# Rebalancing the PEER routing and gate-building phase across ScalarE, GpSimd and VectorE, with an extra hand-over point around the softmax exponential

A Trainium2 kernel in Tile, reviewed for correctness before it was run.

## The reference

~~~python
import jax, jax.numpy as jnp
from jax import lax
import numpy as np
D_MODEL = 2048
BATCH = 1
SEQ = 512
DEPTH = 1
CHUNK = 64
FOX_HEADS = 8
FOX_HEAD_DIM = 128
FOX_WIDTH = FOX_HEADS * FOX_HEAD_DIM
QUERY_BLOCK = 128
RWKV_HEADS = 16
RWKV_HEAD_DIM = 64
RWKV_WIDTH = RWKV_HEADS * RWKV_HEAD_DIM
W_LORA = 96
A_LORA = 96
G_LORA = 256
D_MIX = FOX_WIDTH + RWKV_WIDTH
FOX_COLS = 4 * FOX_WIDTH + FOX_HEADS
RWKV_COLS = 3 * RWKV_WIDTH + W_LORA + A_LORA + G_LORA
IN_COLS = FOX_COLS + RWKV_COLS
PEER_HEADS = 8
PEER_NKEYS = 128
PEER_N_EXPERTS = PEER_NKEYS * PEER_NKEYS
PEER_DK = 256
PEER_DK_HALF = PEER_DK // 2
PEER_TOPK = 16
PEER_TOKEN_BLOCK = 128
NORM_EPS = 1e-6
GN_EPS = 64e-5
kernel_name = "hybrid_fox_rwkv7_peer_block"
def rms_norm(x, w):
    xf = x.astype(jnp.float32)
    y = xf * lax.rsqrt(jnp.mean(xf * xf, axis=-1, keepdims=True) + NORM_EPS)
    return (y * w.astype(jnp.float32)).astype(x.dtype)
def fox_mixer(cols, q_norm_w, k_norm_w, f_bias):
    B, S, _ = cols.shape
    q, k, v, gate = [cols[..., i * FOX_WIDTH:(i + 1) * FOX_WIDTH] for i in range(4)]
    f_logit = cols[..., 4 * FOX_WIDTH:] + f_bias
    heads = lambda t: t.reshape(B, S, FOX_HEADS, FOX_HEAD_DIM).transpose(0, 2, 1, 3)
    q = rms_norm(heads(q), q_norm_w)
    k = rms_norm(heads(k), k_norm_w)
    v = heads(v)
    log_f = jax.nn.log_sigmoid(f_logit.astype(jnp.float32)).transpose(0, 2, 1)
    cum = jnp.cumsum(log_f, axis=-1)
    scale = FOX_HEAD_DIM ** -0.5
    outs = []
    for i in range(S // QUERY_BLOCK):
        lo, hi = i * QUERY_BLOCK, (i + 1) * QUERY_BLOCK
        s = jnp.einsum('bhqd,bhkd->bhqk', q[:, :, lo:hi], k[:, :, :hi]).astype(jnp.float32) * scale
        s = s + (cum[:, :, lo:hi, None] - cum[:, :, None, :hi])
        causal = jnp.arange(lo, hi)[:, None] >= jnp.arange(hi)[None, :]
        p = jax.nn.softmax(jnp.where(causal, s, -jnp.inf), axis=-1)
        outs.append(jnp.einsum('bhqk,bhkd->bhqd', p.astype(v.dtype), v[:, :, :hi]))
    o = jnp.concatenate(outs, axis=2).transpose(0, 2, 1, 3).reshape(B, S, FOX_WIDTH)
    return o * jax.nn.sigmoid(gate)
def rwkv7_recurrence(r, w, k, v, a, b):
    B, S, H, N = r.shape
    to_chunks = lambda t: t.astype(jnp.float32).transpose(1, 0, 2, 3).reshape(S // CHUNK, CHUNK, B, H, N)
    def step(state, inp):
        r_t, w_t, k_t, v_t, a_t, b_t = inp
        sa = jnp.einsum('bhij,bhj->bhi', state, a_t)
        state = state * w_t[:, :, None, :] + sa[..., None] * b_t[:, :, None, :] + v_t[..., None] * k_t[:, :, None, :]
        return state, jnp.einsum('bhij,bhj->bhi', state, r_t)
    def chunk_step(state, chunk_inp):
        return lax.scan(step, state, chunk_inp)
    state0 = jnp.zeros((B, H, N, N), jnp.float32)
    _, y = lax.scan(chunk_step, state0, tuple(to_chunks(t) for t in (r, w, k, v, a, b)))
    return y.reshape(S, B, H, N).transpose(1, 0, 2, 3)
def rwkv7_mixer(cols, mu, w0, w_up, a0, a_up, g_up, k_k, k_a, r_k, ln_w, ln_b):
    B, S, _ = cols.shape
    prev = jnp.pad(cols, ((0, 0), (1, 0), (0, 0)))[:, :-1]
    cols = cols + (prev - cols) * mu
    W = RWKV_WIDTH
    r, k, v = cols[..., :W], cols[..., W:2 * W], cols[..., 2 * W:3 * W]
    wd = cols[..., 3 * W:3 * W + W_LORA]
    ad = cols[..., 3 * W + W_LORA:3 * W + W_LORA + A_LORA]
    gd = cols[..., 3 * W + W_LORA + A_LORA:]
    w_raw = -jax.nn.softplus(-(w0 + jnp.tanh(wd) @ w_up).astype(jnp.float32)) - 0.5
    decay = jnp.exp(-jnp.exp(w_raw))
    a = jax.nn.sigmoid((a0 + ad @ a_up).astype(jnp.float32))
    g = jax.nn.sigmoid(gd) @ g_up
    heads = lambda t: t.reshape(B, S, RWKV_HEADS, RWKV_HEAD_DIM)
    kk = heads((k * k_k).astype(jnp.float32))
    kk = kk / jnp.maximum(jnp.sqrt(jnp.sum(kk * kk, axis=-1, keepdims=True)), 1e-12)
    k = k * (1 + (a - 1) * k_a).astype(k.dtype)
    r_h, k_h, v_h, a_h = heads(r), heads(k), heads(v), heads(a)
    y = rwkv7_recurrence(r_h, heads(decay), k_h, v_h, -kk, kk * a_h)
    mean = jnp.mean(y, axis=-1, keepdims=True)
    var = jnp.mean(jnp.square(y - mean), axis=-1, keepdims=True)
    y = ((y - mean) * lax.rsqrt(var + GN_EPS)).reshape(B, S, W)
    y = (y * ln_w.astype(jnp.float32) + ln_b.astype(jnp.float32)).astype(cols.dtype)
    bonus = jnp.sum(r_h * k_h * r_k, axis=-1, keepdims=True) * v_h
    y = y + bonus.reshape(B, S, W)
    return y * g
def peer_route(h, w_query, sub_keys):
    T = h.shape[0]
    q = (h @ w_query).reshape(T, PEER_HEADS, 2, PEER_DK_HALF).astype(jnp.float32)
    s = jnp.einsum('thpd,hpkd->thpk', q, sub_keys.astype(jnp.float32))
    top_s, top_i = lax.top_k(s, PEER_TOPK)
    cand_s = (top_s[:, :, 0, :, None] + top_s[:, :, 1, None, :]).reshape(T, PEER_HEADS, PEER_TOPK * PEER_TOPK)
    cand_i = (top_i[:, :, 0, :, None] * PEER_NKEYS + top_i[:, :, 1, None, :]).reshape(T, PEER_HEADS, PEER_TOPK * PEER_TOPK)
    best_s, best_pos = lax.top_k(cand_s, PEER_TOPK)
    experts = jnp.take_along_axis(cand_i, best_pos, axis=-1)
    gates = jax.nn.softmax(best_s, axis=-1)
    return experts.reshape(T, PEER_HEADS * PEER_TOPK), gates.reshape(T, PEER_HEADS * PEER_TOPK)
def peer_experts(h, experts, gates, u, v):
    T, D = h.shape
    E = experts.shape[-1]
    nb = T // PEER_TOKEN_BLOCK
    def block(args):
        hb, eb, gb = args
        act = jax.nn.gelu(jnp.einsum('ted,td->te', u[eb], hb), approximate=False)
        return jnp.einsum('te,ted->td', (gb * act).astype(v.dtype), v[eb])
    out = lax.map(block, (h.reshape(nb, PEER_TOKEN_BLOCK, D),
                          experts.reshape(nb, PEER_TOKEN_BLOCK, E),
                          gates.reshape(nb, PEER_TOKEN_BLOCK, E)))
    return out.reshape(T, D)
def hybrid_layer(x, c, w_ada, b_ada, norm_mix_w, w_in, fox_q_norm_w, fox_k_norm_w, fox_f_bias,
                 rwkv_mu, rwkv_w0, rwkv_w_up, rwkv_a0, rwkv_a_up, rwkv_g_up, rwkv_k_k, rwkv_k_a,
                 rwkv_r_k, rwkv_ln_w, rwkv_ln_b, w_out, norm_ffn_w, peer_w_query, peer_sub_keys,
                 peer_u, peer_v):
    B, S, D = x.shape
    mod = jax.nn.silu(c) @ w_ada + b_ada
    sh1, sc1, g1, sh2, sc2, g2 = jnp.split(mod, 6, axis=-1)
    h = rms_norm(x, norm_mix_w) * (1 + sc1[:, None]) + sh1[:, None]
    proj = h @ w_in
    y_fox = fox_mixer(proj[..., :FOX_COLS], fox_q_norm_w, fox_k_norm_w, fox_f_bias)
    y_rwkv = rwkv7_mixer(proj[..., FOX_COLS:], rwkv_mu, rwkv_w0, rwkv_w_up, rwkv_a0, rwkv_a_up,
                         rwkv_g_up, rwkv_k_k, rwkv_k_a, rwkv_r_k, rwkv_ln_w, rwkv_ln_b)
    mix = jnp.concatenate([y_fox, y_rwkv], axis=-1) @ w_out
    x = x + g1[:, None] * mix
    h2 = rms_norm(x, norm_ffn_w) * (1 + sc2[:, None]) + sh2[:, None]
    tok = h2.reshape(B * S, D)
    experts, gates = peer_route(tok, peer_w_query, peer_sub_keys)
    ffn = peer_experts(tok, experts, gates, peer_u, peer_v).reshape(B, S, D)
    return x + g2[:, None] * ffn
def setup_inputs(seed: int = 0) -> dict:
    key = jax.random.key(seed)
    ks = jax.random.split(key, 28)
    n = lambda k, shape, s: jax.random.normal(k, shape, jnp.float32) * s
    L = DEPTH
    return {
        "x": n(ks[0], (BATCH, SEQ, D_MODEL), 1.0),
        "c": n(ks[1], (BATCH, D_MODEL), 1.0),
        "w_ada": n(ks[2], (L, D_MODEL, 6 * D_MODEL), D_MODEL ** -0.5),
        "b_ada": n(ks[3], (L, 6 * D_MODEL), 0.02),
        "norm_mix_w": 1.0 + n(ks[4], (L, D_MODEL), 0.02),
        "w_in": n(ks[5], (L, D_MODEL, IN_COLS), D_MODEL ** -0.5),
        "fox_q_norm_w": 1.0 + n(ks[6], (L, FOX_HEAD_DIM), 0.02),
        "fox_k_norm_w": 1.0 + n(ks[7], (L, FOX_HEAD_DIM), 0.02),
        "fox_f_bias": jax.random.uniform(ks[8], (L, FOX_HEADS), jnp.float32, 2.0, 5.0),
        "rwkv_mu": jax.random.uniform(ks[9], (L, RWKV_COLS), jnp.float32, 0.0, 1.0),
        "rwkv_w0": jax.random.uniform(ks[10], (L, RWKV_WIDTH), jnp.float32, -5.0, 1.0),
        "rwkv_w_up": n(ks[11], (L, W_LORA, RWKV_WIDTH), W_LORA ** -0.5),
        "rwkv_a0": n(ks[12], (L, RWKV_WIDTH), 0.1),
        "rwkv_a_up": n(ks[13], (L, A_LORA, RWKV_WIDTH), A_LORA ** -0.5),
        "rwkv_g_up": n(ks[14], (L, G_LORA, RWKV_WIDTH), G_LORA ** -0.5),
        "rwkv_k_k": 0.85 + n(ks[15], (L, RWKV_WIDTH), 0.05),
        "rwkv_k_a": 1.0 + n(ks[16], (L, RWKV_WIDTH), 0.05),
        "rwkv_r_k": n(ks[17], (L, RWKV_HEADS, RWKV_HEAD_DIM), 0.1),
        "rwkv_ln_w": 1.0 + n(ks[18], (L, RWKV_WIDTH), 0.02),
        "rwkv_ln_b": n(ks[19], (L, RWKV_WIDTH), 0.02),
        "w_out": n(ks[20], (L, D_MIX, D_MODEL), D_MIX ** -0.5),
        "norm_ffn_w": 1.0 + n(ks[21], (L, D_MODEL), 0.02),
        "peer_w_query": n(ks[22], (L, D_MODEL, PEER_HEADS * PEER_DK), D_MODEL ** -0.5),
        "peer_sub_keys": n(ks[23], (L, PEER_HEADS, 2, PEER_NKEYS, PEER_DK_HALF), PEER_DK_HALF ** -0.5),
        "peer_u": n(ks[24], (L, PEER_N_EXPERTS, D_MODEL), D_MODEL ** -0.5),
        "peer_v": n(ks[25], (L, PEER_N_EXPERTS, D_MODEL), PEER_HEADS ** -0.5),
    }
def reference(x, c, w_ada, b_ada, norm_mix_w, w_in, fox_q_norm_w, fox_k_norm_w, fox_f_bias,
              rwkv_mu, rwkv_w0, rwkv_w_up, rwkv_a0, rwkv_a_up, rwkv_g_up, rwkv_k_k, rwkv_k_a,
              rwkv_r_k, rwkv_ln_w, rwkv_ln_b, w_out, norm_ffn_w, peer_w_query, peer_sub_keys,
              peer_u, peer_v):
    for l in range(DEPTH):
        x = hybrid_layer(x, c, w_ada[l], b_ada[l], norm_mix_w[l], w_in[l], fox_q_norm_w[l],
                         fox_k_norm_w[l], fox_f_bias[l], rwkv_mu[l], rwkv_w0[l], rwkv_w_up[l],
                         rwkv_a0[l], rwkv_a_up[l], rwkv_g_up[l], rwkv_k_k[l], rwkv_k_a[l],
                         rwkv_r_k[l], rwkv_ln_w[l], rwkv_ln_b[l], w_out[l], norm_ffn_w[l],
                         peer_w_query[l], peer_sub_keys[l], peer_u[l], peer_v[l])
    return x
_drawn_inputs = setup_inputs
def setup_inputs(seed=0):
    import zlib
    import numpy as np
    out = dict(_drawn_inputs(seed))
    spreads = {}
    factors = {'norm_mix_w': 3.672,
     'fox_q_norm_w': 8.0,
     'fox_k_norm_w': 8.0,
     'rwkv_a0': 3.43,
     'rwkv_ln_w': 45.944,
     'rwkv_ln_b': 41.776,
     'norm_ffn_w': 21.767,
     'rwkv_k_k': 5.896}
    for name, (base, spread) in spreads.items():
        noise = np.random.default_rng([zlib.crc32(name.encode()), seed]).standard_normal(out[name].shape)
        drawn = base * np.exp(spread * noise) if base else spread * noise
        out[name] = __import__('jax').numpy.asarray(drawn.astype(out[name].dtype))
    for name, factor in factors.items():
        out[name] = (out[name] * factor).astype(out[name].dtype)
    return out
~~~

## The kernel before

This version passed the check below.

Parts that the change does not touch are left out, as marked.

~~~python
from contextlib import ExitStack
import concourse.bass as bass
import concourse.tile as tile
from concourse import mybir
from concourse.masks import make_identity
from concourse._compat import with_exitstack
F32 = mybir.dt.float32
F32R = mybir.dt.float32r
U32 = mybir.dt.uint32
I32 = mybir.dt.int32
AF = mybir.ActivationFunctionType
ALU = mybir.AluOpType
AX = mybir.AxisListType
PSUM = bass.MemoryType.PSUM
DRAM = bass.MemoryType.DRAM
P = 128
T = 512
D = 2048
NK = D // P
NFB = 8
CH = 32
NT = T // P
PRE = 3
NW = 23
EXP_M05 = 0.6065306597126334
@with_exitstack
def block_kernel(ctx: ExitStack, tc: tile.TileContext, I: dict, O: dict, dbg=None):
    nc = tc.nc
    dbg = dbg or {}
    V, S, G, PE = nc.vector, nc.scalar, nc.gpsimd, nc.tensor
    const = ctx.enter_context(tc.tile_pool(name="const", bufs=1))
    dram = ctx.enter_context(tc.tile_pool(name="dram", bufs=1, space=DRAM))
    ident = const.tile([P, P], F32, name="ident")
    make_identity(nc, ident)
    ones = const.tile([P, P], F32, name="ones")
    G.memset(ones, 1.0)
    cvals = const.tile([P, 4], F32, name="cvals")
    V.memset(cvals[:, 0:1], 1e-6)
    V.memset(cvals[:, 1:2], 64e-5)
    V.memset(cvals[:, 2:3], 1.0)
    V.memset(cvals[:, 3:4], 0.0)
    eps_rms, eps_gn = cvals[:, 0:1], cvals[:, 1:2]
    mhalf = const.tile([P, NT], F32, name="mhalf")
    G.memset(mhalf, -0.5)
    mod = const.tile([P, 6, NK], F32, name="mod")
    nw = const.tile([P, 2, NK], F32, name="nw")
    nc.sync.dma_start(nw, I["nw"])
    c16 = const.tile([P, NK], F32, name="c16")
    nc.sync.dma_start(c16, I["c16"])
    ba = const.tile([P, 96], F32, name="ba")
    nc.sync.dma_start(ba, I["bada"])
    mus = const.tile([P, 28], F32, name="mus")
    nc.sync.dma_start(mus, I["mu"])
    rwp = const.tile([P, 8, 8], F32, name="rwp")
    nc.sync.dma_start(rwp, I["rwp"])
    foxp = const.tile([P, 4], F32, name="foxp")
    nc.sync.dma_start(foxp, I["foxp"])
    ymix_d = dram.tile([NK, P, T], F32, name="ymix_d")
    x1_d = dram.tile([NK, P, T], F32, name="x1_d")
    bigp = ExitStack()
    p_h = bigp.enter_context(tc.tile_pool(name="p_h", bufs=1))
    hh = p_h.tile([P, NK, T], F32R, name="hh")
    hl = p_h.tile([P, NK, T], F32R, name="hl")
    p_w = bigp.enter_context(tc.tile_pool(name="p_w", bufs=1))
    adp = ExitStack()
    p_ad = adp.enter_context(tc.tile_pool(name="p_ad", bufs=1, side="right"))
    ps_pj = bigp.enter_context(tc.tile_pool(name="ps_pj", bufs=2, space=PSUM, reuse_waits="tile"))
    ps = bigp.enter_context(tc.tile_pool(name="psx", bufs=4, space=PSUM, reuse_waits="tile"))
    psc = bigp.enter_context(tc.tile_pool(name="psc", bufs=1, space=PSUM, reuse_waits="tile"))
    def bank(name):
        return ps.tile([P, T], F32, tag="g", name=name)
    def pbank(tag, name):
        return psc.tile([P, T], F32, tag=tag, name=name)
    def pjbank(name):
        return ps_pj.tile([P, T], F32, tag="pj", name=name)
    HK = NK // 2
    more = []
    def load_w(src, tag):
        strm.n_raw += 1
        pool, t_, b_ = (more[0], "raw+", 2) if more and strm.n_raw % 5 < 2 else (p_w, "raw", 3)
        raw = pool.tile([P, HK, P], F32, tag=t_, name=tag + "raw", bufs=b_)
        nc.sync.dma_start(raw, src)
        return raw, tag
    def split_raw(raw, tag):
        wh = p_w.tile([P, HK, P], F32R, tag="wh", name=tag + "h", bufs=3)
        wl = p_w.tile([P, HK, P], F32R, tag="wl", name=tag + "l", bufs=3)
        S.copy(wh, raw)
        eng = G if tag[:4] == "win0" or tag[:2] == "wq" else V
        eng.tensor_tensor(wl, raw, wh.bitcast(F32), op=ALU.subtract)
        return wh, wl
# ... lines 91 to 94 left out
    class Stream:
        SPLIT = 3
# ... lines 97 to 141 left out
    class Clock:
        def __init__(self):
            self.now, self.gens, self.n, self.v = 0.0, [], 0, 0.0
        def dve(self, cost):
            self.v = max(self.v, self.now) + cost
            return self.v - self.now
# ... lines 148 to 150 left out
        def run(self, filler):
            live = True
            while live or self.gens:
                due = [g for g in self.gens if g[0] <= self.now]
                if due:
                    g = min(due, key=lambda g: g[1:3])
                    r = next(g[3], None)
                    if r is None:
                        self.gens.remove(g)
                    else:
                        self.now += r[0]
                        g[0] = self.now + r[1]
                elif live:
                    r = next(filler, None)
                    if r is None:
                        live = False
                    else:
                        self.now += r[0]
                else:
                    self.now = min(g[0] for g in self.gens)
    def table_set(name):
# ... lines 172 to 175 left out
    class Norm:
# ... lines 177 to 182 left out
        def rstd(self):
            rc = self.pool.tile([P, 2, NT], F32, name=self.tag + "rc")
# ... lines 185 to 187 left out
            dg = self.pool.tile([P, NT, P], F32, name=self.tag + "dg")
# ... lines 189 to 195 left out
    NE = P
    ND = 320
    HB = T - P - ND
    TG = 32
    NTG = ND // TG
    GG = 4
    GB = 8
    NG = NE // GB
    NB = 11
    LAST = 5
# ... lines 206 to 226 left out
    with ExitStack() as x0:
        x0.enter_context(tc.manual_schedule(engines={mybir.EngineType.DVE, mybir.EngineType.PE}))
        p0 = x0.enter_context(tc.tile_pool(name="ph0", bufs=1, reuse_waits="tile"))
        KD, WB = 8, 12
        sg = p0.tile([P, NK], F32, name="sg")
# ... lines 232 to 235 left out
        c32 = p0.tile([P, NK - KD, 32], F32, name="c32")
        V.tensor_scalar(c32, c16[:, KD:, None].to_broadcast([P, NK - KD, 32]), 1.0 / 32, None, op0=ALU.mult)
        xt = p0.tile([P, NK, T], F32, name="xt")
        def ada_load(jj):
            w = []
            for a in range(8):
                w.append(p0.tile([P, 2, T], F32, tag="wada", name=f"wada{jj}{a}", bufs=WB))
                nc.sync.dma_start(w[-1], I["wada"][jj, :, a * 2:(a + 1) * 2, :])
            return w
        def ada_part(jj, w, acc):
# ... lines 246 to 251 left out
            for k in range(KD):
                a, wk = acc[k % 2], w[k // 2][:, k % 2, :]
                if k < 2:
                    V.tensor_scalar(a, wk, c16[:, k:k + 1], None, op0=ALU.mult)
                else:
                    V.scalar_tensor_tensor(a, wk, c16[:, k:k + 1], a, op0=ALU.mult, op1=ALU.add)
                if k == KD - 2:
# ... lines 259 to 275 left out
        def first_h(k):
            wm = p0.tile([P, 1], F32, tag="wm", name=f"wm{k}", bufs=2)
            V.scalar_tensor_tensor(wm, mod[:, 1, k:k + 1], 1.0, nw[:, 0, k:k + 1], op0=ALU.add, op1=ALU.mult)
            xn = xt[:, k, :]
            V.tensor_mul(xn, xn, rs)
            S.activation(xn, xn, AF.Identity, bias=mod[:, 0, k:k + 1], scale=wm)
            S.copy(hh[:, k, :], xn)
            G.tensor_tensor(hl[:, k, :], xn, hh[:, k, :].bitcast(F32), op=ALU.subtract)
# ... lines 284 to 290 left out
        accs = lambda jj: [p0.tile([P, T], F32, tag=f"acc{i}", name=f"acc{jj}{i}", bufs=2) for i in range(2)]
        norm = Norm(p0, "n1")
        xs = [p0.tile([P, T], F32, tag=f"acc{i}", name=f"n1x{i}", bufs=2) for i in range(2)]
        for k in range(NK):
            x = xs[k] if k < 2 else p0.tile([P, T], F32, tag="prd", name=f"n1sq{k}", bufs=3)
# ... lines 296 to 308 left out
        rs = p0.tile([P, T], F32, name="rs")
        S.copy(rs, drain(half))
        first += [pbank("pw", "wR02ps")] + [bank(f"wL{i}ps") for i in range(4)]
        for jj in range(8):
# ... lines 313 to 316 left out
            if jj < 7:
                acc = accs(jj + 1)
                part = ada_part(jj + 1, w[jj + 1], acc)
                for _ in range(PRE if jj else 0):
                    next(part)
            ada_mod(jj)
# ... lines 323 to 327 left out
    def ada_late(pool, pace):
        steps = [(n, a) for n in range(32, 96, 2) for a in range(0, NK, 2)]
        def load(n, a):
            w = pool.tile([P, 2, 2 * P], F32, tag="ada", name=f"wadl{n}_{a}", bufs=2)
# ... lines 332 to 334 left out
        for i, (n, a) in enumerate(steps):
            nxt = load(*steps[i + 1]) if i + 1 < len(steps) else None
            if a == 0:
                acc = pool.tile([P, 2 * P], F32, tag="adacc", name=f"accl{n}", bufs=2)
            for k in range(2):
                if a + k == 0:
                    V.tensor_scalar(acc, w[:, 0, :], c16[:, 0:1], None, op0=ALU.mult)
                else:
                    V.scalar_tensor_tensor(acc, w[:, k, :], c16[:, a + k:a + k + 1], acc, op0=ALU.mult, op1=ALU.add)
            yield 0.0, pace
# ... lines 345 to 353 left out
    def ada_sum(n, acc):
        psa = (bank(f"psa{n}") if done["h"] else pbank("pu", f"psa{n}"))[:, 0:2]
        for j in range(2):
            PE.matmul(psa[:, j:j + 1], acc[:, j * P:(j + 1) * P], ones[:, 0:1], start=True, stop=True)
        V.tensor_tensor(mod[:, n // NK, n % NK:n % NK + 2], psa, ba[:, n:n + 2], op=ALU.add)
        done["ada"] = n + 2
    with ExitStack() as mx:
        pc = mx.enter_context(tc.tile_pool(name="pc", bufs=1))
        p1 = mx.enter_context(tc.tile_pool(name="p1", bufs=1, reuse_waits="tile"))
        bones = pc.tile([P, P], F32R, name="bones")
        cen = pc.tile([P, P], F32R, name="cen")
        mask = pc.tile([P, 2, P], F32, name="mask")
# ... lines 366 to 371 left out
        rmask = pc.tile([P, T], F32, name="rmask")
        V.memset(rmask, 1.0)
        V.memset(rmask.rearrange("p (c s) -> p c s", s=CH)[:, :, 0:1], 0.0)
        zid = pc.tile([P, CH, 8], F32, name="zid")
        G.memset(zid, 0.0)
        for q in range(4):
            zs = zid[q * 32:(q + 1) * 32, q * 8:q * 8 + 8, :]
            G.memset(zs, 1.0)
            G.affine_select(zs, zs, pattern=[[1, 8], [-1, 8]], compare_op=ALU.is_equal, fill=0.0, base=0,
                            channel_multiplier=0)
        st = [pc.tile([P, P], F32, name=f"st{i}") for i in range(2)]
        for x in st:
            G.memset(x, 0.0)
        zb = pc.tile([P, 2, NT, P], F32, name="zb")
        G.memset(zb, 0.0)
        omu = pc.tile([P, 28], F32, name="omu")
        V.tensor_scalar(omu, mus, -1.0, 1.0, op0=ALU.mult, op1=ALU.add)
        rwc = pc.tile([P, NFB], F32, name="rwc")
        V.tensor_scalar(rwc, rwp[:, :, 3], -1.0, 1.0, op0=ALU.mult, op1=ALU.add)
        V.tensor_mul(foxp[:, 3:4], foxp[:, 0:1], foxp[:, 1:2])
        md = dram.tile([2, 32, CH, CH], F32, name="md")
        zd = dram.tile([2, 32, CH, CH], F32, name="zd")
        ncum_d = dram.tile([8, T], F32, name="ncum_d")
        def shift(psrc, dst, bi, np_=P):
            tmp = p1.tile([P, T], F32, tag="w", name=f"sh{bi}", bufs=NW)
            V.memset(tmp[:, 0:1], 0.0)
            S.activation(tmp[:np_, 1:T], psrc[:np_, 0:T - 1], AF.Copy, scale=mus[:np_, bi:bi + 1])
            V.scalar_tensor_tensor(dst[:np_], psrc[:np_], omu[:np_, bi:bi + 1], tmp[:np_], op0=ALU.mult, op1=ALU.add)
        tw = pc.tile([P, T], F32, name="tw")
        adz = pc.tile([P, T], F32, name="adz")
        sgd = pc.tile([P, 2, T], F32, name="sgd")
        def t2(name):
            return p1.tile([P, T], F32, tag="w", name=name, bufs=NW)
# ... lines 405 to 419 left out
        def lora_post(i, pj):
            if i == 0:
# ... lines 422 to 426 left out
                V.scalar_tensor_tensor(f1, f0, -1.0, f0, op0=ALU.mult, op1=ALU.max)
                S.activation(f1, f1, AF.Exp, scale=-1.0)
                V.tensor_scalar(f2, f1, 1.0, None, op0=ALU.add)
                S.activation(f3, f2, AF.Ln)
# ... lines 431 to 439 left out
            elif i == 1:
                shift(pj, adz, 1, 96)
            else:
                gz = t2(f"gz{i}")
                shift(pj, gz, i)
                S.activation(sgd[:, i - 2, :], gz, AF.Sigmoid)
        ready, placed = set(), set()
        def emit(k, y):
            if "ymix" in dbg:
                nc.sync.dma_start(dbg["ymix"][k], y)
            if done["h"]:
                split_h(k, y)
                placed.add(k)
            else:
                nc.sync.dma_start(ymix_d[k], y)
                ready.add(k)
# ... lines 456 to 465 left out
        def rwkv(fb, r, k, v):
            n = str(fb)
            par = lambda i: rwp[:, fb, i:i + 1]
            up = p1.tile([P, 4, P], F32, tag="up", name="up" + n, bufs=2)
# ... lines 470 to 473 left out
            PE.matmul(b0, up[:96, 0, :], tw[:96], start=True, stop=True)
            S.activation(sg, b0, AF.Sigmoid, bias=par(0))
            b0 = bank("ba" + n)
            PE.matmul(b0, up[:96, 1, :], adz[:96], start=True, stop=True)
            S.activation(a, b0, AF.Sigmoid, bias=par(1))
            c = t2("c" + n)
            V.tensor_tensor_scan(c, rmask, sg, 0.0, op0=ALU.mult, op1=ALU.add)
            pp, pinv, pprev = t2("pp" + n), t2("pinv" + n), t2("pprev" + n)
            G.tensor_sub(pprev, c, sg)
            with table_set("natural_log_exp_and_others"):
                S.activation(pp, c, AF.Exp, scale=-EXP_M05)
                S.activation(pinv, c, AF.Exp, scale=EXP_M05)
                S.activation(pprev, pprev, AF.Exp, scale=-EXP_M05)
            sq = t2("ksq" + n)
            S.activation(sq, k, AF.Square, scale=par(2))
            sqp = parts(sq, "ks" + n)
            yield 1.7, 9.4
# ... lines 491 to 495 left out
            S.activation(inv, x, AF.Ln)
            S.activation(inv, inv, AF.Exp, scale=-0.5)
            V.tensor_mul(x, x, inv)
            V.scalar_tensor_tensor(x, x, -0.5, inv, op0=ALU.mult, op1=ALU.mult)
            V.scalar_tensor_tensor(inv, x, 1.5, inv, op0=ALU.add, op1=ALU.mult)
            V.scalar_tensor_tensor(inv, k, par(2), inv, op0=ALU.mult, op1=ALU.mult)
            ar = p1.tile([P, 2, T], F32, tag="ar", name="ar" + n, bufs=2)
# ... lines 503 to 505 left out
            pend = p1.tile([P, T // CH, 1], F32, tag="pend", name="pend" + n, bufs=2)
# ... lines 507 to 530 left out
            mnc = p1.tile([P, 2, NT, CH], F32, tag="mnc", name="mnc" + n)
# ... lines 532 to 537 left out
            msys = p1.tile([P, CH, CH], F32, tag="msys", name="msys" + n)
            for q in range(4):
                bounce(msys[q * 32:(q + 1) * 32], mdv)
            zz = p1.tile([P, CH, 8], F32, tag="zz", name="zz" + n)
# ... lines 542 to 544 left out
            for s_ in range(CH - 2, -1, -1):
                m = CH - s_
                pr = p1.tile([P, 8, CH], F32, tag="pr", name=f"pr{s_}" + n)
# ... lines 548 to 558 left out
            qk = p1.tile([P, NT, 2, P], F32, tag="qk", name="qk" + n)
            qb = p1.tile([P, NT, 2, P], F32, tag="qb", name="qb" + n)
# ... lines 561 to 571 left out
            def gram(i, u, dst):
# ... lines 573 to 580 left out
                for h in range(2):
                    bv = bs[h].rearrange("p (u w t) -> p u w t", u=2, w=2)
                    mn = p1.tile([P, 2, P], F32, tag="mn", name=f"mn{i}{u}{h}s" + n, bufs=3)
# ... lines 584 to 636 left out
            for c_ in range(T // CH):
# ... lines 638 to 643 left out
                if c_:
                    pw = pbank("pw", f"pw{c_}" + n)[:, :P]
                    PE.matmul(pw, aht[:, us], so, start=True, stop=True)
                    V.tensor_tensor(uh[qs, us], uh[qs, us], pw[qs], op=ALU.add)
                else:
                    for h in range(2):
                        G.memset(so[h * 64:h * 64 + 64, h * 64:h * 64 + 64], 0.0)
# ... lines 651 to 664 left out
                if q == 3:
# ... lines 666 to 669 left out
                    for h in range(2):
                        hs = slice(h * 64, h * 64 + 64)
                        PE.matmul(by[hs, us], uh[:, t * P + h * 64:t * P + h * 64 + 64], qb[:, t, h, :],
                                  start=False, stop=True)
                else:
                    PE.matmul(by[:, cs], so, ar[:, 1, cs], start=(q == 0), stop=False)
                yield (1.2 if q == 3 else 0.5), 0.25
            done["chain"] = fb
            y, yh = t2("y" + n), t2("yh" + n)
# ... lines 679 to 691 left out
            with table_set("natural_log"):
                S.activation(y2, b0, AF.Ln, bias=eps_gn, scale=1.0 / 64)
            S.activation(y2, y2, AF.Exp, scale=-0.5)
            V.tensor_mul(yc, yc, y2)
            V.tensor_scalar(yc, yc, par(5), par(6), op0=ALU.mult, op1=ALU.add)
# ... lines 697 to 705 left out
        def rstd(ss, n, scale):
            m = p1.tile([P, 2, NT], F32, tag="rq", name="rq" + n, bufs=2)
            x, y = (m[:, i, :] for i in range(2))
            V.tensor_scalar(x, ss, scale, 1e-6, op0=ALU.mult, op1=ALU.add)
            G.tensor_tensor(y, x, mhalf, op=ALU.pow)
            return y
# ... lines 712 to 724 left out
        def fox_k(hd, pj):
# ... lines 726 to 732 left out
            ss = p1.tile([P, NT], F32, tag="kss", name="kss" + n, bufs=1)
# ... lines 734 to 760 left out
        def fox_g(hd, pj):
# ... lines 762 to 769 left out
            pt = p1.tile([P, 10, P], F32, tag="pt", name="pt" + n)
            off = [0, 4, 7, 9]
            def attend(i):
                L = (i + 1) * P
# ... lines 774 to 779 left out
                m = p1.tile([P, 4], F32, tag="m", name=f"m{i}" + n, bufs=2)
                V.tensor_reduce(m[:, 0:1], s[:, :L], axis=AX.X, op=ALU.max)
                V.tensor_scalar(m[:, 1:2], m[:, 0:1], -1.0, None, op0=ALU.mult)
                S.activation(s[:, :L], s[:, :L], AF.Exp, bias=m[:, 1:2], accum_out=m[:, 2:3])
                V.reciprocal(m[:, 3:4], m[:, 2:3])
                V.tensor_scalar(s[:, :L], s[:, :L], m[:, 3:4], None, op0=ALU.mult)
# ... lines 786 to 808 left out
            yield 2.52, 0.0
        ck = Clock()
        wo = []
        def fill():
            ck.spawn(ada_late(p_ad, 3.6), 2)
            rkv = [t2(x + "0") for x in "rkv"]
            for b in range(3):
                shift(first[b], rkv[b], 4 + 8 * b)
            for i in range(4):
                lora_post(i, first[3 + i])
            ck.spawn(rwkv(0, *rkv), 0)
            plan = []
            def decide():
                if not rq and not fq:
                    return
                r = rq and (rq[0][2] or done["z"] >= rq[0][1] - 2 or not fq)
                plan.append((rq if r else fq).pop(0))
                o, a, b = plan[-1]
                strm.units += halves(I["win"][wix[o](a, b)], f"w{o}{a}{b}")
# ... lines 828 to 831 left out
            while plan:
# ... lines 833 to 835 left out
                if o == "R":
# ... lines 837 to 841 left out
                    if b == 2:
                        ck.spawn(rwkv(a, *rkv), 0)
                else:
                    ck.spawn((fox_q, fox_k, fox_v, fox_g)[b](a, ps_), 1)
            done["h"] = True
            while done["ada"] < 48:
                yield 0.3, 0.0
            for k in range(NK):
                ck.spawn(place(k), 3)
            while done["chain"] < NFB - 1:
                yield 0.3, 0.0
            wo.extend([pjbank("wo0ps"), pjbank("wo1ps"), pbank("pw", "wo2ps"), pbank("pu", "wo3ps")])
            yield from strm.outer(wo, range(NK), placed)
        ck.run(fill())
    g_d = dram.tile([NTG, P, NE, TG], F32, name="g_d")
    def blocks(out, tag):
# ... lines 858 to 861 left out
    p_t = bigp.enter_context(tc.tile_pool(name="p_t", bufs=1, reuse_waits="tile"))
    SL = (P, HB)
    h2t = [p_t.tile([P, D], F32, name=f"h2t{i}") for i in range(2)]
    idx = [p_t.tile([P, SL[i]], I32, name=f"idx{i}") for i in range(2)]
    gat = [p_t.tile([P, SL[i]], F32, name=f"gat{i}") for i in range(2)]
    with ExitStack() as ox:
        po = ox.enter_context(tc.tile_pool(name="po", bufs=1, reuse_waits="tile"))
        x1 = po.tile([P, NK, T], F32, name="x1")
        norm = Norm(po, "n2")
        sq = {}
        def evac():
            n = 0
            for pj in blocks(wo, "wo"):
# ... lines 875 to 877 left out
                xr = po.tile([P, T], F32, tag="xr", name=f"xr{n}", bufs=2)
                nc.sync.dma_start(xr, I["xT"][:, n, :])
                V.scalar_tensor_tensor(x1[:, n, :], pj, mod[:, 2, n:n + 1], xr, op0=ALU.mult, op1=ALU.add)
                sq[n] = po.tile([P, T], F32, tag="sq", name=f"n2sq{n}", bufs=3)
# ... lines 882 to 885 left out
                n += 1
        ck = Clock()
        ck.run(evac())
        adp.close()
        for k in (NK - 2, NK - 1):
            norm.add(sq.pop(k), False, k == NK - 1)
        rs = drain(norm.rstd())
        wm2 = po.tile([P, NK], F32, name="wm2")
        V.scalar_tensor_tensor(wm2, mod[:, 4, :], 1.0, nw[:, 1, :], op0=ALU.add, op1=ALU.mult)
        for k in range(NK):
# ... lines 896 to 899 left out
            S.copy(hh[:, k, :], xn)
            (V if k % 3 == 0 else G).tensor_tensor(hl[:, k, :], xn, hh[:, k, :].bitcast(F32), op=ALU.subtract)
            if "h2" in dbg:
                nc.sync.dma_start(dbg["h2"][k], xn)
        wq = [pjbank("wq0ps"), pjbank("wq1ps"), pbank("pw", "wq2ps"), pbank("pu", "wq3ps")]
        drain(strm.outer(wq, range(NK)))
        xd = po.tile([P, NK, 2, HB], F32, name="xd")
        V.tensor_copy(xd, x1[:, :, None, ND:ND + HB].to_broadcast([P, NK, 2, HB]))
        for i in range(2):
            for k in range(0, NK, 4):
                bt = bank(f"h2t{i}{k}")
                for m in range(4):
                    src = xd[:, k + m].rearrange("p a t -> p (a t)") if i else x1[:, k + m, T - P:]
                    PE.transpose(bt[:, m * P:(m + 1) * P], src, ident)
                S.copy(h2t[i][:, k * P:(k + 4) * P], bt)
        if "x1" in dbg:
            nc.sync.dma_start(dbg["x1"], x1_d)
    p_a = bigp.enter_context(tc.tile_pool(name="p_a", bufs=1, reuse_waits="tile"))
    act = {}
    def scores(e):
        ps = yield from strm.project(f"u{e}", ND)
        act[e] = p_a.tile([P, ND], F32, tag="at", name=f"at{e}", bufs=NB)
        S.activation(act[e], ps[:, :ND], AF.Gelu)
    with ExitStack() as rx:
        pr = rx.enter_context(tc.tile_pool(name="pr", bufs=1, reuse_waits="tile"))
        iota = pr.tile([P, P], F32, name="iota")
        G.iota(iota, pattern=[[1, P]], base=0, channel_multiplier=0, allow_small_or_imprecise_dtypes=True)
        i256 = pr.tile([P, 16], F32, name="i256")
        V.tensor_scalar(i256, iota[:, :16], 256.0, None, op0=ALU.mult)
        sel = pr.tile([P, 3, NT, P], F32, name="sel")
        NEG = -3e38
        rr = ExitStack()
        px = rr.enter_context(tc.tile_pool(name="px", bufs=1, side="right", reuse_waits="tile"))
        done["route"] = done["sc"] = 0
        def route(n, pj, tops):
            h, p_ = divmod(n, 2)
            tv, ti = tops
            while done["sc"] < n - 1:
                yield 0.0, 0.5
            sk = px.tile([P, P], F32, tag="sk", name=f"sk{n}", bufs=2)
            nc.sync.dma_start(sk, I["sk"][n])
            qs = px.tile([P, T], F32, tag="qs", name=f"qs{n}", bufs=3)
            S.copy(qs, pj)
            yield 0.0, 3.0
            b0 = bank(f"sc{n}")
            for t in range(NT):
                PE.matmul(b0[:, t * P:(t + 1) * P], qs[:, t * P:(t + 1) * P], sk, start=True, stop=True)
            sc = px.tile([P, NT, P], F32, tag="sc", name=f"scs{n}", bufs=3)
            S.copy(sc.rearrange("p t k -> p (t k)"), b0)
            yield 0.85, 1.0
            for t in range(NT):
                V.max(tv[:, p_, t, 0:8], sc[:, t, :])
                V.max_index(ti[:, p_, t, 0:8], tv[:, p_, t, 0:8], sc[:, t, :])
                s2 = px.tile([P, P], F32, tag="s2", name=f"s2{n}{t}", bufs=2)
                V.match_replace(s2, tv[:, p_, t, 0:8], sc[:, t, :], NEG)
                V.max(tv[:, p_, t, 8:16], s2)
                V.max_index(ti[:, p_, t, 8:16], tv[:, p_, t, 8:16], s2)
                yield 0.0, ck.dve(1.05)
            done["sc"] += 1
            if not p_:
                done["route"] += 1
                return
            bv = px.tile([P, NT, 16], F32, tag="bv", name=f"bv{h}", bufs=2)
            bi = px.tile([P, 5, NT, 16], U32, tag="bi", name=f"bi{h}", bufs=1)
            cd = px.tile([P, NT, 112], F32, tag="cd", name=f"cd{h}", bufs=1)
            for u, (a0, a1, nb) in enumerate(((0, 4, 16), (4, 16, 4))):
                na = a1 - a0
                V.tensor_tensor(cd[:, :, u * 64:u * 64 + na * nb].rearrange("p t (a b) -> p t a b", b=nb),
                                tv[:, 0, :, a0:a1, None].to_broadcast([P, NT, na, nb]),
                                tv[:, 1, :, None, 0:nb].to_broadcast([P, NT, na, nb]), op=ALU.add)
            for t in range(NT):
                cf = cd[:, t, :]
                V.max(bv[:, t, 0:8], cf)
                V.max_index(bi[:, 0, t, 0:8], bv[:, t, 0:8], cf)
                s2 = px.tile([P, P], F32, tag="s2", name=f"c2{h}{t}", bufs=2)
                V.match_replace(s2[:, :112], bv[:, t, 0:8], cf, NEG)
                V.max(bv[:, t, 8:16], s2[:, :112])
                V.max_index(bi[:, 0, t, 8:16], bv[:, t, 8:16], s2[:, :112])
                yield 0.0, ck.dve(1.35)
            V.tensor_scalar(bi[:, 1], bi[:, 0], 240, 4, op0=ALU.bitwise_and, op1=ALU.logical_shift_left)
            V.tensor_scalar(bi[:, 2], bi[:, 0], 15, 8, op0=ALU.bitwise_and, op1=ALU.logical_shift_left)
            V.tensor_scalar(bi[:, 3], bi[:, 0], 124, 6, op0=ALU.bitwise_and, op1=ALU.logical_shift_left)
            V.tensor_scalar(bi[:, 4], bi[:, 0], 3, 8, op0=ALU.bitwise_and, op1=ALU.logical_shift_left)
            bf = px.tile([P, 5, NT * 16], F32, tag="bf", name=f"bf{h}", bufs=1)
            V.tensor_copy(bf, bi.rearrange("p a t s -> p a (t s)"))
            V.scalar_tensor_tensor(bf[:, 1, :], bf[:, 3, :], -3072.0, bf[:, 1, :], op0=ALU.add, op1=ALU.max)
            V.scalar_tensor_tensor(bf[:, 2, :], bf[:, 0, :], 64.0, bf[:, 2, :], op0=ALU.is_lt, op1=ALU.mult)
            V.tensor_tensor(bf[:, 2, :], bf[:, 2, :], bf[:, 4, :], op=ALU.max)
            tf = px.tile([P, 2, NT, 16], F32, tag="tf", name=f"tf{h}", bufs=2)
            V.tensor_copy(tf, ti)
            V.tensor_tensor(tf.rearrange("p a t s -> p (a t) s"), tf.rearrange("p a t s -> p (a t) s"),
                            i256[:, None, :].to_broadcast([P, 2 * NT, 16]), op=ALU.add)
            gx = sel[:, 2, :, h * 16:(h + 1) * 16]
            V.tensor_tensor(gx, bv, bv[:, :, 0:1].to_broadcast([P, NT, 16]), op=ALU.subtract)
            eqs = []
            for q_ in range(2):
                eq = px.tile([P, NT, 16, 16], F32, tag="eq", name=f"eq{h}{q_}", bufs=2)
                V.tensor_tensor(eq, tf[:, q_, :, None, :].to_broadcast([P, NT, 16, 16]),
                                bf[:, 1 + q_, :].rearrange("p (t s) -> p t s", s=16)[:, :, :, None].to_broadcast(
                                    [P, NT, 16, 16]), op=ALU.subtract)
                eqs.append(eq)
            S.activation(gx, gx, AF.Exp)
            yield 0.0, ck.dve(5.4) + 0.5
            gs = px.tile([P, NT, 1], F32, tag="gs", name=f"gs{h}", bufs=2)
            V.tensor_reduce(gs[:, :, 0], gx, axis=AX.X, op=ALU.add)
            V.reciprocal(gs, gs)
            V.tensor_tensor(gx, gx, gs.to_broadcast([P, NT, 16]), op=ALU.mult)
            for q_ in range(2):
                V.tensor_reduce(sel[:, q_, :, h * 16:(h + 1) * 16], eqs[q_], axis=AX.X, op=ALU.min,
                                apply_absolute_value=True)
            ck.dve(2.6)
            done["route"] += 1
        NTD = (ND + P - 1) // P
        selT = pr.tile([P, 3, NTD * P], F32, name="selT")
        def gates():
            while done["route"] < NK:
                yield 0.0, 1.0
            rr.close()
            pg = rx.enter_context(tc.tile_pool(name="pg", bufs=1, side="right", reuse_waits="tile"))
            fi = pr.tile([P, 2, P], F32, name="fi")
            fb = pr.tile([P, 2, HB], F32, name="fb")
            V.scalar_tensor_tensor(fi, sel[:, 0, NT - 2:, :], float(P), sel[:, 1, NT - 2:, :],
                                   op0=ALU.mult, op1=ALU.add)
            nc.sync.dma_start(fb[:HB, 0, :], fi[HB:, 0, :HB])
            nc.sync.dma_start(fb[:HB, 1, :], sel[HB:, 2, NT - 2, :HB])
            V.tensor_copy(fb[HB:, 0, :], fi[HB:, 0, HB:])
            V.tensor_copy(fb[HB:, 1, :], sel[HB:, 2, NT - 2, HB:])
            V.tensor_copy(idx[0], fi[:, 1, :])
            V.tensor_copy(gat[0], sel[:, 2, NT - 1, :])
            for i in range(3):
                b0 = bank(f"st{i}")
                for t in range(NTD):
                    PE.transpose(b0[:, t * P:(t + 1) * P], sel[:, i, t, :], ident)
                S.copy(selT[:, i, :], b0[:, :NTD * P])
            V.tensor_copy(idx[1], fb[:, 0, :])
            V.tensor_copy(gat[1], fb[:, 1, :])
            yield 0.6, 1.0
            def quad(i, t0):
                return selT[:, i, t0:t0 + 4, None].to_broadcast([P, 4, P])
            io4 = iota[:, None, :].to_broadcast([P, 4, P])
            def onehots(x):
                q, t0 = x % (TG // 4), x * 4
                oa = pg.tile([P, 4, P], F32, tag="oa", name=f"oa{t0}", bufs=4)
                ob = pg.tile([P, 4, P], F32, tag="ob", name=f"ob{t0}", bufs=4)
                if q in (1, 4, 6):
                    for u in range(4):
                        G.tensor_scalar(oa[:, u, :], iota, selT[:, 0, t0 + u:t0 + u + 1], None, op0=ALU.is_equal)
                else:
                    V.tensor_tensor(oa, io4, quad(0, t0), op=ALU.is_equal)
                if q in (0, 3, 7):
                    for u in range(4):
                        V.tensor_scalar(ob[:, u, :], iota, selT[:, 1, t0 + u:t0 + u + 1],
                                        selT[:, 2, t0 + u:t0 + u + 1], op0=ALU.is_equal, op1=ALU.mult)
                else:
                    V.tensor_tensor(ob, io4, quad(1, t0), op=ALU.is_equal)
                    for u in range(4):
                        S.activation(ob[:, u, :], ob[:, u, :], AF.Copy, scale=selT[:, 2, t0 + u:t0 + u + 1])
                return oa, ob
            nq = TG // 4
            ahead = [onehots(0), onehots(1), onehots(2)]
            yield 0.0, 2.5
            for x in range(NTG * nq):
                tg, q = divmod(x, nq)
                if q == 0:
                    gst = pg.tile([P, NE, TG], F32, tag="gst", name=f"gst{tg}", bufs=2)
                oa, ob = ahead.pop(0)
                b0 = bank(f"gp{tg}_{q}")
                for u in range(4):
                    PE.matmul(b0.rearrange("p (j t) -> p t j", t=4)[:, u, :], oa[:, u, :], ob[:, u, :],
                              start=True, stop=True)
                S.copy(gst[:, :, q * 4:(q + 1) * 4], b0.rearrange("p (j t) -> p j t", t=4))
                if q == nq - 1:
                    nc.sync.dma_start(g_d[tg, :, :GB], gst[:, :GB])
                    nc.sync.dma_start(g_d[tg, :, GB:], gst[:, GB:])
                if x + 3 < NTG * nq:
                    ahead.append(onehots(x + 3))
                yield 0.85, 0.65
            done["gates"] = True
        ck = Clock()
        def fill2():
            n = 0
            for ps_ in blocks(wq, "wq"):
                if isinstance(ps_, tuple):
                    yield ps_
                    continue
                while done["route"] < n - 3:
                    yield 0.3, 0.0
                if n % 2 == 0:
                    tops = (px.tile([P, 2, NT, 16], F32, tag="tv", name=f"tv{n}", bufs=2),
                            px.tile([P, 2, NT, 16], U32, tag="ti", name=f"ti{n}", bufs=2))
                ck.spawn(route(n, ps_, tops))
                n += 1
            for _ in range(4):
                yield 1.0, 0.0
            ck.spawn(gates(), delay=12.0)
            done["gates"] = False
            for e in range(NB - LAST):
                yield from scores(e)
            while not done["gates"]:
                yield 0.3, 0.0
            for e in range(NB - LAST, NB):
                yield from scores(e)
        ck.run(fill2())
        if "sel" in dbg:
            nc.sync.dma_start(dbg["sel"], sel)
    with ExitStack() as ex:
        ex.enter_context(tc.manual_schedule(engines={mybir.EngineType.Pool, mybir.EngineType.DVE}))
        pe = ex.enter_context(tc.tile_pool(name="pe", bufs=1, reuse_waits="tile"))
        acc = pe.tile([P, NK, ND], F32, name="acc")
        dot = [pe.tile([P, SL[i]], F32, name=f"dot{i}") for i in range(2)]
        fold = pe.tile([P, HB], F32, name="fold")
        WC = ND // 2
        wx = [pe.tile([P, 2, WC], F32R, name=f"wx{i}") for i in range(2)]
        more.append(pe)
        strm.load, strm.bufs = 8, 5
        W = {}
        gts = {}
        rows = {}
        gathers = [(side, i, c) for side in range(2) for i in (1, 0) for c in range(SL[i])]
        NS = len(gathers)
        def gather(s_):
            if s_ >= NS:
                return
            side, i, c_ = gathers[s_]
            b_ = pe.tile([P, D], F32, tag="rows", name=f"rows{s_}", bufs=4)
            G.indirect_dma_start(out=b_, out_offset=None, in_=I["vn" if side else "un"],
                                 in_offset=bass.IndirectOffsetOnAxis(ap=idx[i][:, c_:c_ + 1], axis=0))
            rows[s_] = b_
        def consume(s_):
            if s_ not in rows:
                return
            side, i, c_ = gathers[s_]
            b_ = rows.pop(s_)
            h, g = h2t[i], gat[i]
            if side == 0:
                V.scalar_tensor_tensor(b_, b_, 1.0, h, op0=ALU.mult, op1=ALU.mult, accum_out=dot[i][:, c_:c_ + 1])
                if c_ == SL[i] - 1:
                    S.activation(dot[i], dot[i], AF.Gelu)
                    V.tensor_mul(g, g, dot[i])
            elif c_ == 0:
                V.tensor_scalar(h, b_, g[:, 0:1], None, op0=ALU.mult)
            else:
                V.scalar_tensor_tensor(h, b_, g[:, c_:c_ + 1], h, op0=ALU.mult, op1=ALU.add)
        def weigh(e):
            g, b = divmod(e, GG)
            if b == 0:
                gts[g] = pe.tile([P, NTG, GG, TG], F32, tag="gt", name=f"gt{g}", bufs=2)
# ... lines 1147 to 1149 left out
        def split_w(e):
            s_ = e % (GB + 1)
            wh, wl = wx if s_ == GB else (x[:, 2 * s_:2 * s_ + 2, ND:ND + WC] for x in (hh, hl))
            at = act.pop(e).rearrange("p (k t) -> p k t", t=WC)
            S.copy(wh, at)
            V.tensor_tensor(wl, at, wh.bitcast(F32), op=ALU.subtract)
            W[e] = (wh, wl)
        def combine(g, d):
# ... lines 1158 to 1161 left out
            if g == 0:
                V.tensor_copy(acc[:, d, :], po_)
            else:
                V.tensor_tensor(acc[:, d, :], acc[:, d, :], po_, op=ALU.add)
        slot = 0
# ... lines 1167 to 1169 left out
        def fetch(n):
            xf[n] = pe.tile([P, 4, T], F32, tag="rows", name=f"xf{n}", bufs=4)
# ... lines 1172 to 1188 left out
        for i, step in enumerate(plan):
            spent += 2 if step[0] == "s" and step[1] >= NB else step[0] == "c"
            while slot * total < NS * 1.05 * (spent - 6) and slot < NS + 1:
                gather(slot + 3)
                consume(slot)
                slot += 1
            if step[0] == "s":
# ... lines 1196 to 1199 left out
                if e == GB - 1:
                    for b in range(GB):
                        split_w(b)
            else:
                g, d = step[1:]
                if d == NK - 1 and g + 1 < NG:
# ... lines 1206 to 1220 left out
def host_inputs(inputs):
    import numpy as np
    g = {k: np.asarray(v) for k, v in inputs.items()}
    A = np.ascontiguousarray
# ... lines 1225 to 1277 left out
def kernel(**inputs):
# ... lines 1279 to 1283 left out
    ins = {n: nc.dram_tensor(n, a.shape, mybir.dt.from_np(a.dtype), kind="ExternalInput").ap()
           for n, a in arrays.items()}
    out = nc.dram_tensor("out", (NK, P, T), F32, kind="ExternalOutput").ap()
# ... lines 1287 to 1292 left out
~~~

## The change

The change moves work in the routing phase to the engines that have room for it. In `route`, the exponential over a head's selected scores is emitted only after the modelled VectorE time of the preceding block, so ScalarE is not queued behind operands that are not ready. In `onehots`, two of every eight quads build the first one-hot on ScalarE as `Relu(1 - |sel - iota|)`. The second one-hot is always compared on VectorE, then scaled by the gates in one GpSimd multiply, except for one quad in eight that ScalarE scales.

~~~diff
--- before.py
+++ after.py
@@ -997,10 +997,11 @@
                 V.tensor_tensor(eq, tf[:, q_, :, None, :].to_broadcast([P, NT, 16, 16]),
                                 bf[:, 1 + q_, :].rearrange("p (t s) -> p t s", s=16)[:, :, :, None].to_broadcast(
                                     [P, NT, 16, 16]), op=ALU.subtract)
                 eqs.append(eq)
+            yield 0.0, ck.dve(5.4)
             S.activation(gx, gx, AF.Exp)
-            yield 0.0, ck.dve(5.4) + 0.5
+            yield 0.0, 2.0
             gs = px.tile([P, NT, 1], F32, tag="gs", name=f"gs{h}", bufs=2)
             V.tensor_reduce(gs[:, :, 0], gx, axis=AX.X, op=ALU.add)
             V.reciprocal(gs, gs)
             V.tensor_tensor(gx, gx, gs.to_broadcast([P, NT, 16]), op=ALU.mult)
@@ -1040,21 +1041,20 @@
             def onehots(x):
                 q, t0 = x % (TG // 4), x * 4
                 oa = pg.tile([P, 4, P], F32, tag="oa", name=f"oa{t0}", bufs=4)
                 ob = pg.tile([P, 4, P], F32, tag="ob", name=f"ob{t0}", bufs=4)
-                if q in (1, 4, 6):
+                if q in (2, 6):
                     for u in range(4):
-                        G.tensor_scalar(oa[:, u, :], iota, selT[:, 0, t0 + u:t0 + u + 1], None, op0=ALU.is_equal)
+                        S.activation(oa[:, u, :], iota, AF.Abs, bias=selT[:, 0, t0 + u:t0 + u + 1], scale=-1.0)
+                    S.activation(oa, oa, AF.Relu, bias=cvals[:, 2:3], scale=-1.0)
                 else:
                     V.tensor_tensor(oa, io4, quad(0, t0), op=ALU.is_equal)
-                if q in (0, 3, 7):
-                    for u in range(4):
-                        V.tensor_scalar(ob[:, u, :], iota, selT[:, 1, t0 + u:t0 + u + 1],
-                                        selT[:, 2, t0 + u:t0 + u + 1], op0=ALU.is_equal, op1=ALU.mult)
-                else:
-                    V.tensor_tensor(ob, io4, quad(1, t0), op=ALU.is_equal)
+                V.tensor_tensor(ob, io4, quad(1, t0), op=ALU.is_equal)
+                if q == 4:
                     for u in range(4):
                         S.activation(ob[:, u, :], ob[:, u, :], AF.Copy, scale=selT[:, 2, t0 + u:t0 + u + 1])
+                else:
+                    G.tensor_tensor(ob, ob, quad(2, t0), op=ALU.mult)
                 return oa, ob
             nq = TG // 4
             ahead = [onehots(0), onehots(1), onehots(2)]
             yield 0.0, 2.5
~~~

## The check

The check is the build for the chip, then a run in the instruction-level simulator with its race detector on. The run must end, and the outputs must be finite and agree with the reference within bounds. The ways it can end:

A. it passes
B. a data race: two accesses to the same memory (SBUF, PSUM or DRAM) that nothing orders, a PSUM bank conflict among them
C. a semaphore race: a wait that different increments can meet, or an increment or clear that is not ordered with a wait and can change what the wait sees
D. deadlock or hang: instructions wait on each other for ever, whether the build finds the cycle, the simulator stops, or the run times out
E. NaN or inf turns up in an output or on the way
F. wrong values: finite, but they differ from the reference by more than the check allows
G. a read of memory that was never written or still holds another tile's data, or an access out of bounds
H. the build refuses the kernel: no space, an operand or instruction that the hardware rules do not allow, or a check of the builder such as low-precision accumulation
I. the chip stops the program with an error

## The review, before the run

**Ordering of the new yield in `route`.** No explicit semaphore exists in this code, so Tile derives every wait from the traced order. The new `yield 0.0, ck.dve(5.4)` lets other generators trace between the `eq` writes and the `Exp`.
- Live across the two yields are `gx`, which is the head's own slice `sel[:, 2, :, h * 16:(h + 1) * 16]`, and the two `eq` tiles.
- The single-buffer tiles `cd`, `bi` and `bf` have their last read before the first yield. So do `bv`, `tf`, `tv` and `ti`.
- Within one generator, `V` subtract, `S` Exp, then `V` reduce keep their traced order on `gx`.

**`eq` slots.** The tag has two slots and a head uses both until its reduces.
- The danger is the next head writing its `eq` before this head's reduces are traced.
- The next odd route waits on `done["sc"] < n - 1`. It then needs 3.0 + 0.85 + 1.0, four 1.05 steps and four 1.35 steps, at least 14.45 in all.
- The current head needs 5.4 + 5.4 + 2.0 = 12.8 from its own score completion. VectorE contention delays both through the shared `ck.v`, and the later route has more VectorE steps to queue.
- If the two did cross, this block has no `manual_schedule`. The older reduces would be ready and could be scheduled ahead of the blocked write, so no slot cycle follows.

**Termination.** Every route still increments `done["route"]` once, so the `gates` wait for `NK` ends and `rr.close()` follows the last use of `px`. The filler waits advance the clock by 0.3 per trip.

**`oa` on ScalarE (q = 2, 6).**
- Four `Abs` calls cover all of `[P, 4, P]` before the in-place `Relu` reads it, so nothing unwritten is read.
- `bias=cvals[:, 2:3]` is the column set to 1.0 in the `const` pool, which stays live. The per-token bias is a `[P, 1]` fp32 slice of `selT`.
- The indices come from `min |tf + 256*slot - 256*pos|`. A match gives an integer from 0 to 127 and a mismatch at least 129, so the indices are exact integers.
- `|sel - iota|` is therefore 0 or at least 1, and `Relu(1 - d)` is exactly 1 or 0. The result equals `is_equal`.
- The Trainium skill's ScalarE activation page lists abs and relu as fillers present in every table set. Neither a missing function nor a spline error is likely beside Gelu.

**`ob`.** `V.tensor_tensor(... is_equal)` now runs for every quad, so each element is written before scaling.
- The `q == 4` branch loops over all four tokens.
- The other branch is `G.tensor_tensor(ob, ob, quad(2, t0), op=ALU.mult)`. All its operands are in SBUF, the broadcast has matching shape, and the in-place access pattern is identical.
- Either way the value is 1 × gate or 0 × gate, as before. Gates are finite softmax values.
- Chains V→G→PE and V→S→PE are ordinary cross-engine dependencies that Tile orders.

**`oa`/`ob` slots.** Three quads are ahead, and the fourth slot frees after the matmuls of quad `x`, which are traced before `onehots(x + 3)`. That is four tiles against `bufs=4`, unchanged. The new ScalarE first writes read only `selT` and `iota` and need a free slot, so traced order stays a valid serial order.

**Space, banks and bounds.** No tile was added or resized. The PSUM bank `gp`, `gst` and the `g_d` stores are untouched. The last token is 319, inside `selT`'s 384 columns. VectorE operands start at partition 0, so no quadrant mismatch arises.

**Least trusted place.** The ScalarE `Abs`/`Relu` pair deserves the least trust, as the only new function use. Second is the longer `eq` lifetime. Neither shows a concrete failure.

Chances: A 89%, B 1%, C 1%, D 3%, E 1%, F 2%, G 1%, H 2%, I 0%.

Forecast: A

## The result

The version passed the check.

## An earlier try

An earlier version of this change was refused by the build:

~~~text
AssertionError: tensor_tensor on nc.gpsimd: is_equal with in0 dt.float32, in1 dt.float32 and out dt.float32 has no Pool-engine datapath: with a floating-point out the Pool engine runs only pow, or add, subtract and mult on floating-point inputs (neuron-cc: NCC_IBIR766 "the Pool engine only supports pow/add/subtract/mult for float TensorTensor", or NCC_IXCG966 / NCC_IXCG083 when in0 is a 32- or 64-bit integer); use nc.vector.tensor_tensor
  line 1102, in block_kernel: ck.run(fill2())
  line 157, in run: r = next(g[3], None)
  line 1059, in gates: ahead = [onehots(0), onehots(1), onehots(2)]
  line 1046, in onehots: G.tensor_tensor(oa, io4, quad(0, t0), op=ALU.is_equal)
~~~

From that version to this one:

~~~diff
--- before.py
+++ after.py
@@ -1036,30 +1036,30 @@
             V.tensor_copy(gat[1], fb[:, 1, :])
             yield 0.6, 1.0
             def quad(i, t0):
                 return selT[:, i, t0:t0 + 4, None].to_broadcast([P, 4, P])
             io4 = iota[:, None, :].to_broadcast([P, 4, P])
             def onehots(x):
                 q, t0 = x % (TG // 4), x * 4
                 oa = pg.tile([P, 4, P], F32, tag="oa", name=f"oa{t0}", bufs=4)
                 ob = pg.tile([P, 4, P], F32, tag="ob", name=f"ob{t0}", bufs=4)
-                if q not in (3, 7):
-                    G.tensor_tensor(oa, io4, quad(0, t0), op=ALU.is_equal)
+                if q in (2, 6):
+                    for u in range(4):
+                        S.activation(oa[:, u, :], iota, AF.Abs, bias=selT[:, 0, t0 + u:t0 + u + 1], scale=-1.0)
+                    S.activation(oa, oa, AF.Relu, bias=cvals[:, 2:3], scale=-1.0)
                 else:
                     V.tensor_tensor(oa, io4, quad(0, t0), op=ALU.is_equal)
-                if q in (0, 2, 5, 7):
-                    for u in range(4):
-                        V.tensor_scalar(ob[:, u, :], iota, selT[:, 1, t0 + u:t0 + u + 1],
-                                        selT[:, 2, t0 + u:t0 + u + 1], op0=ALU.is_equal, op1=ALU.mult)
-                else:
-                    V.tensor_tensor(ob, io4, quad(1, t0), op=ALU.is_equal)
+                V.tensor_tensor(ob, io4, quad(1, t0), op=ALU.is_equal)
+                if q == 4:
                     for u in range(4):
                         S.activation(ob[:, u, :], ob[:, u, :], AF.Copy, scale=selT[:, 2, t0 + u:t0 + u + 1])
+                else:
+                    G.tensor_tensor(ob, ob, quad(2, t0), op=ALU.mult)
                 return oa, ob
             nq = TG // 4
             ahead = [onehots(0), onehots(1), onehots(2)]
             yield 0.0, 2.5
             for x in range(NTG * nq):
                 tg, q = divmod(x, nq)
                 if q == 0:
                     gst = pg.tile([P, NE, TG], F32, tag="gst", name=f"gst{tg}", bufs=2)
                 oa, ob = ahead.pop(0)
~~~

## Which parts matter

Each of these was run through the same check:

- the change without its part at lines 1001 to 1002 (from `S.activation(gx, gx, AF.Exp)`) of the kernel before: passed the check
- the change without its part at lines 1044 to 1057 (from `if q in (1, 4, 6):`) of the kernel before: passed the check

## Why

**Pool operation.** This is the one place where evidence of a failure exists. The earlier try had `G.tensor_tensor(oa, io4, quad(0, t0), op=ALU.is_equal)`. The build refused it, because in a `tensor_tensor` with a floating-point output the Pool engine runs only "pow, or add, subtract and mult on floating-point inputs".

In `onehots` the present version builds `oa` on VectorE, or on ScalarE when `q` is 2 or 6, and compares `ob` on VectorE with `V.tensor_tensor(ob, io4, quad(1, t0), op=ALU.is_equal)`. There it gives GpSimd only `G.tensor_tensor(ob, ob, quad(2, t0), op=ALU.mult)`, which is on that list, and the build took it. The old `G.tensor_scalar(..., op0=ALU.is_equal)` had built, so leave to compare in one instruction form does not carry over to another.

**Order on `ob`.** The VectorE comparison writes all of `ob`. GpSimd, or ScalarE when `q == 4`, then scales it in place, and the matmuls read it last. All three are traced in that order on one tile, so Tile derives both waits. Of the 80 quads, 70 take GpSimd and 10 take ScalarE, and both branches scale all four tokens. Had the comparison been left inside only one branch, the other would have multiplied a tile that was never written.

**Numbers on `oa`.** `Abs` with `scale=-1.0` and the `selT` column as bias gives |sel − iota|. The indices come from `tensor_reduce(... op=ALU.min, apply_absolute_value=True)` over integers. A matching slot gives 0 to 127 and any other at least 129.

The distance is therefore 0 or at least 1, and `Relu` with `bias=cvals[:, 2:3]` (set to 1.0) returns exactly 1 or 0, as `is_equal` did. With a fractional index, `is_equal` would give 0 while this form would give a partial weight, so the swap rests on integer indices. The four `Abs` calls fill the tile before `Relu` reads it.

**Slots of `oa` and `ob`.** Three quads are held in `ahead`. The matmuls of quad `x` are traced before `onehots(x + 3)`, so the tile taking the fourth step round reuses a slot whose readers already stand earlier in the code.

**The yield before `Exp`.** What lives across the two yields is `gx` and two `eq` tiles.
- `gx` is the head's own sixteen columns of `sel`.
- `gates` reads `sel` only after `done["route"]` reaches `NK`, and an odd route raises that count after its reduces.
- In uncontended modelled time the head reaches its reduces at 12.8 after its scores. The next odd route starts after those scores and cannot write its `eq` before 14.45. Before the change the first figure was 11.3.
- If they did cross, nothing in this block fixes the order with `manual_schedule`, so the older reduces could still run and free the slots.

The version passed, and it also passed with either part left out, so neither part depends on the other.

**Not settled.** No run shows whether two heads' `eq` tiles ever cross in traced order, or what the build does if they do (not run). No timing is shown, so whether the new split is faster is not settled.

## On a chip

The check says nothing of speed. The Trainium skill's GPSIMD page puts a two-input elementwise add there at roughly twice VectorE's time and says its SBUF interfaces are shared with VectorE instructions that have two SBUF inputs, so the new multiply and the comparisons may hold each other up on a chip. No chip run is shown.

## The review in hindsight

The forecast was right. The steps that carried it were the integer argument for `Relu(1 - d)`, the remark that every element of `ob` is compared before it is scaled, and the list of what stays live across the new yield.

There is one real gap. On the new GpSimd instruction the review said "All its operands are in SBUF, the broadcast has matching shape, and the in-place access pattern is identical." That covers memory and shape but not whether the Pool engine has the operation at all. The earlier try failed on exactly that question, one operation away, at `onehots(0)`, whose `q` of 0 took the GpSimd branch.

The printed code offers partial guidance. It uses `G.tensor_tensor` with `ALU.pow` and `ALU.subtract`, and the old GpSimd comparison was a `tensor_scalar`. The review needed a sentence on `mult`, and this line deserved a place beside `Abs`/`Relu` among the least trusted.

The `eq` timing sum is worked out without contention. The review argued that contention delays the later route too, without working it out, and gave a second argument that does not need the sum.

## What to carry to other kernels

When elementwise work moves to GpSimd, check the operation itself for that instruction form and dtype: the build refused a float `is_equal` as `tensor_tensor` and accepted `mult`, although `is_equal` as `tensor_scalar` had built. When a comparison is replaced by arithmetic such as `Relu(1 - |a - b|)`, show that the operands are either equal or at least 1 apart, as exact integers are, since at any distance strictly between 0 and 1 the two disagree. When a yield is added to a generator, list the tiles that stay live across it, and compare their slot counts with when the next trip can first write.
